# A change to a kernel

A Trainium2 kernel in raw Bass. Each change is traced through the code before it is run; then its result is given, and at the end why.

## The inputs

From the reference program:

~~~python
D_MODEL = 1024
BATCH = 1
SEQ = 2048
DEPTH = 1
CHUNK = 64
N_META = 16
LEAD_PAD = CHUNK - N_META
EPS = 1e-6
MIX_WIDTH = D_MODEL
M_HEADS = 4
M_WIDTH = MIX_WIDTH // 2
M_HEAD_DIM = M_WIDTH // M_HEADS
CONV_K = 4
G_HEADS = 4
G_WIDTH = MIX_WIDTH - M_WIDTH
G_V_DIM = G_WIDTH // G_HEADS
G_K_DIM = G_V_DIM // 2
G_K_WIDTH = G_HEADS * G_K_DIM
G_RANK = 16
G_TAU = 16.0
N_GROUPS = 4
EXPERTS_PER_GROUP = 8
N_EXPERTS = N_GROUPS * EXPERTS_PER_GROUP
TOP_K = 2
D_EXPERT = D_MODEL // 4
EXPERT_BLOCK = 128
IN_SPLITS = (2 * M_WIDTH, M_WIDTH, M_WIDTH, M_HEADS, M_HEADS, G_K_WIDTH, G_K_WIDTH, G_WIDTH, G_WIDTH, G_RANK)
IN_WIDTH = sum(IN_SPLITS)
F32 = jnp.float32
kernel_name = "hybrid_mlstm_gla_hiermoe"
_drawn_inputs = setup_inputs
def setup_inputs(seed: int = 0) -> dict:
    key = jax.random.key(seed)
    ks = jax.random.split(key, 24)
    nrm = lambda k, shape, scale: jax.random.normal(k, shape, F32) * scale
    gains = lambda k, shape: 1.0 + nrm(k, shape, 0.02)
    gate_b = jnp.stack([nrm(ks[6], (DEPTH, M_HEADS), 0.1),
                        jnp.linspace(3.0, 6.0, M_HEADS, dtype=F32) + nrm(ks[7], (DEPTH, M_HEADS), 0.1)], axis=1)
    return {
        "x": nrm(ks[0], (BATCH, SEQ, D_MODEL), 1.0),
        "meta_tokens": nrm(ks[1], (N_META, D_MODEL), 1.0),
        "norm1_g": gains(ks[2], (DEPTH, D_MODEL)),
        "w_in": nrm(ks[3], (DEPTH, D_MODEL, IN_WIDTH), D_MODEL ** -0.5),
        "conv_w": nrm(ks[4], (DEPTH, CONV_K, 2 * M_WIDTH), CONV_K ** -0.5),
        "conv_b": nrm(ks[5], (DEPTH, 2 * M_WIDTH), 0.02),
        "gate_b": gate_b,
        "m_norm_g": gains(ks[8], (DEPTH, M_WIDTH)),
        "a_w2": nrm(ks[9], (DEPTH, G_RANK, G_K_WIDTH), G_RANK ** -0.5),
        "a_b": nrm(ks[10], (DEPTH, G_K_WIDTH), 0.1),
        "g_norm_g": gains(ks[11], (DEPTH, G_WIDTH)),
        "w_out": nrm(ks[12], (DEPTH, MIX_WIDTH, D_MODEL), MIX_WIDTH ** -0.5),
        "norm2_g": gains(ks[13], (DEPTH, D_MODEL)),
        "wr_g": nrm(ks[14], (DEPTH, D_MODEL, N_GROUPS), D_MODEL ** -0.5),
        "br_g": nrm(ks[15], (DEPTH, N_GROUPS), 0.01),
        "wr_e": nrm(ks[16], (DEPTH, D_MODEL, N_EXPERTS), D_MODEL ** -0.5),
        "br_e": nrm(ks[17], (DEPTH, N_EXPERTS), 0.01),
        "w_gate": nrm(ks[18], (DEPTH, N_EXPERTS, D_MODEL, D_EXPERT), D_MODEL ** -0.5),
        "w_up": nrm(ks[19], (DEPTH, N_EXPERTS, D_MODEL, D_EXPERT), D_MODEL ** -0.5),
        "w_down": nrm(ks[20], (DEPTH, N_EXPERTS, D_EXPERT, D_MODEL), D_EXPERT ** -0.5),
        "final_norm_g": gains(ks[21], (D_MODEL,)),
    }
def setup_inputs(seed=0):
    import zlib
    import numpy as np
    out = dict(_drawn_inputs(seed))
    spreads = {}
    factors = {'conv_b': 4.298,
     'm_norm_g': 12.048,
     'g_norm_g': 9.703,
     'br_g': 64.0,
     'br_e': 19.248,
     'final_norm_g': 7.541,
     'norm2_g': 4.149}
    for name, (base, spread) in spreads.items():
        noise = np.random.default_rng([zlib.crc32(name.encode()), seed]).standard_normal(out[name].shape)
        drawn = base * np.exp(spread * noise) if base else spread * noise
        out[name] = __import__('jax').numpy.asarray(drawn.astype(out[name].dtype))
    for name, factor in factors.items():
        out[name] = (out[name] * factor).astype(out[name].dtype)
    return out
~~~

## The kernel

This version passes the check below. Parts that the changes do not touch are left out, as marked.

~~~python
import math
from contextlib import ExitStack
import concourse.bass as bass
from concourse import mybir
D_MODEL, SEQ, N_META = 1024, 2048, 16
EPS = 1e-6
M_HEADS, M_DIM, CONV_K = 4, 128, 4
G_HEADS, G_V, G_K, G_RANK, G_TAU = 4, 128, 64, 16, 16.0
M_WIDTH, G_WIDTH, G_KW = M_HEADS * M_DIM, G_HEADS * G_V, G_HEADS * G_K
N_GROUPS, PER_GROUP = 4, 8
N_EXPERTS = N_GROUPS * PER_GROUP
TOP_K, D_EXPERT = 2, 256
P = 128
KT = D_MODEL // P
CHUNKS = 1 + SEQ // P
# ... lines 16 to 30 left out
S_Q, S_K, S_QKG, S_V, S_O, S_VG, S_GG, S_MISC, S_CODE = [sum(hi - lo for lo, hi in W_SOURCES[:i])
                                                         for i in range(len(W_SOURCES))]
LN_QK = math.log(M_DIM ** -0.5 / 4)
LEVELS = [64, 32, 16, 8, 4, 2, 1]
# ... lines 35 to 60 left out
    if isinstance(index, int):
        return dram[index]
    return dram[bass.ds(index, 1)].rearrange("o p c -> (o p) c")
def place(nc, start, sizes):
    views, pos = {}, 0
    for name, size, dt in sizes:
        views[name] = nc.alloc_sbuf_tensor_at(name, [P, size], dt, offset=start + 4 * pos)[:, :]
        pos += size
    assert pos <= KT * IN_WIDTH
    return views
def router_views(nc, start):
    pairs = [(name + str(p), D_MODEL, dt) for name, dt in (("yT_", F32), ("h_", F32), ("y_hi", F32R), ("y_lo", F32R),
                                                           ("xn2_", F32)) for p in range(2)]
    views = place(nc, start, [("w_lo", KT * D_MODEL, F32R), ("w_hi", KT * D_MODEL, F32R)] + pairs +
# ... lines 75 to 80 stand in the diff
    ctx = ExitStack()
    with ctx:
        def sb(name, shape, dt=F32):
            return ctx.enter_context(nc.sbuf_tensor(name, shape, dt))
        def sem(name):
            return ctx.enter_context(nc.semaphore(name))
        w_in = c_all["region"][:, :].rearrange("p (k n) -> p k n", k=KT)
        a_w2 = sb("a_w2_sb", [G_RANK, G_KW])
        gate_bi = sb("gate_bi", [M_HEADS, 1])
        gate_bf = sb("gate_bf", [M_HEADS, 1])
        x_in = sb("x_in", [P, D_MODEL])
        xn = sb("xn", [P, D_MODEL])
        xss = sb("xss", [P, 1])
        xms = sb("xms", [P, 1])
# ... lines 95 to 111 left out
        cols = sb("cols", [P, 3 * M_HEADS])
# ... lines 113 to 128 left out
        xl = sb("xl", [P, len(LEVELS), 2, P])
        khat = sb("khat", [P, 2 * P])
        aT = sb("aT", [P, G_HEADS, P])
        s_st = sb("s_state", [P, 2, G_V])
        sq = qs[:, :, :].rearrange("p a b -> p (a b)")
        ss8 = sb("ss8", [P, M_HEADS + G_HEADS])
        ms8 = sb("ms8", [P, M_HEADS + G_HEADS])
        rs8 = sb("rs8", [P, M_HEADS + G_HEADS])
        cmask = sb("cmask", [P, P])
        lmask = sb("lmask", [P, len(LEVELS) + 1, P], U8)
        sel = sb("sel", [M_HEADS, M_HEADS, P])
        ones_gk = sb("ones_gk", [P, P])
        y = acc[:, :, :].rearrange("p a b -> p (a b)")
        yT = cth
        lmask_f = em[:, 0, :]
        vrows = em[0:R_ALL, 1, :]
        bank = [ctx.enter_context(nc.psum_tensor(f"bank{i}", [P, 512], F32)) for i in range(8)]
        w_loaded = [sem(f"w_loaded{i}") for i in range(8)]
        vec_loaded, small_loaded = sem("vec_loaded"), sem("small_loaded")
        vec_T, vec_ready = sem("vec_T"), sem("vec_ready")
        consts, masks, consts_v, x_zeroed = sem("consts"), sem("masks"), sem("consts_v"), sem("x_zeroed")
        x_loaded, x_ss, x_rs, xn_ready = sem("x_loaded"), sem("x_ss"), sem("x_rs"), sem("xn_ready")
        xT_ready, xnT_ready = sem("xT_ready"), sem("xnT_ready")
        q_ready, q_out, k_ready, k_out = sem("q_ready"), sem("q_out"), sem("k_ready"), sem("k_out")
        qkg_ready, qkg_out = sem("qkg_ready"), sem("qkg_out")
        v_ready, v_out, o_ready, o_out = sem("v_ready"), sem("v_out"), sem("o_ready"), sem("o_out")
        vg_ready, vg_out = sem("vg_ready"), sem("vg_out")
        gg_ready, gg_tanh, gate_done = sem("gg_ready"), sem("gg_tanh"), sem("gate_done")
        misc_ready, misc_out = sem("misc_ready"), sem("misc_out")
        gT_ready, gates_x, codeT_out = sem("gT_ready"), sem("gates_x"), sem("codeT_out")
        la_ready, gx_ready = sem("la_ready"), sem("gx_ready")
        ln_m, ln_g = sem("ln_m"), sem("ln_g")
        rows_ready, rows_exp = sem("rows_ready"), sem("rows_exp")
# ... lines 162 to 168 left out
        num_ready, h_ready, cu_ready, c_done = sem("num_ready"), sem("h_ready"), sem("cu_ready"), sem("c_done")
# ... lines 170 to 175 left out
        w_out_hi, w_out_lo = sem("w_out_hi"), sem("w_out_lo")
        c_all["mixer_sems"] = range(w_loaded[0].num, w_out_lo.num + 1)
        block = ctx.enter_context(nc.Block())
        N_LOOP = (CHUNKS - 3) // 2
        def chunk_program(eng, mix, before_last=None):
# ... lines 181 to 184 left out
            mix(CHUNKS - 2, (CHUNKS - 2) % 2)
            if before_last:
                before_last()
            mix(CHUNKS - 1, (CHUNKS - 1) % 2)
# ... lines 189 to 192 left out
        def is_last(c):
            return isinstance(c, int) and c == CHUNKS - 1
        @block.sync
        def _(sp):
# ... lines 197 to 209 left out
            for i, (lo, hi) in enumerate(W_SOURCES):
                sp.dma_start(w_in[:, :, pos:pos + hi - lo], w_rows[:, :, lo:hi]).then_inc(w_loaded[min(i, 7)], 16)
                pos += hi - lo
            sp.wait_ge(xn_ready, 1)
            sp.dma_start(x_in[:, :], at(t["x"], 0)).then_inc(x_loaded, 16)
            def mix(c, par):
                if not (isinstance(c, int) and c + 2 >= CHUNKS):
# ... lines 217 to 220 left out
            def before_last():
                sp.wait_ge(misc_ready, CHUNKS)
                w_out = t["w_out"].rearrange("(k p) n -> p k n", p=P)
                raw = views["w_raw"].rearrange("p (k n) -> p k n", k=KT)
                for g in range(2):
                    ks = slice(g * KT // 2, (g + 1) * KT // 2)
                    sp.dma_start(raw[:, ks, :], w_out[:, ks, :]).then_inc(w_out_loaded[g], 16)
                for p in range(2):
                    sp.dma_start(views[f"yT_{p}"], at(t["yT"], 1 + p)).then_inc(c_all["y_loaded"][p], 16)
                    sp.dma_start(views[f"h_{p}"], at(t["x"], p)).then_inc(c_all["x_loaded"][p], 16)
            chunk_program(sp, mix, before_last)
            sp.wait_ge(yT_stored, 16 * CHUNKS)
        @block.gpsimd
        def _(pool):
# ... lines 235 to 257 left out
            for i, half in enumerate(LEVELS):
                size = 2 * half
                m = lmask_f.rearrange("p (b h r) -> p b h r", h=2, r=half)
# ... lines 261 to 265 left out
                link(pool.affine_select(out=lmask_f.rearrange("p (b r) -> p b r", r=size),
                                        in_=lmask_f.rearrange("p (b r) -> p b r", r=size), compare_op=ALU.is_ge,
                                        fill=0.0, base=half - 1, pattern=[[size, P // size], [0, size]],
# ... lines 269 to 276 left out
            def mix(c, par):
                if not (isinstance(c, int) and c + 2 >= CHUNKS):
# ... lines 279 to 285 left out
            def before_last():
                for k in range(KT):
                    at_k = slice(k * D_MODEL, (k + 1) * D_MODEL)
                    pool.wait_ge(w_out_hi, k + 1)
                    pool.tensor_tensor(views["w_lo"][:, at_k], views["w_raw"][:, at_k],
                                       views["w_hi"][:, at_k].bitcast(F32), ALU.subtract).then_inc(w_out_lo, 1)
                pool.wait_ge(w_out_lo, KT)
            chunk_program(pool, mix, before_last)
        @block.scalar
        def _(act):
# ... lines 296 to 300 left out
            def x_norm(m):
# ... lines 302 to 308 left out
                nc.scalar.activation(xn[:, :], x_in[:, :], ACT.Copy, scale=xrs[:, :]).then_inc(xn_ready, 1)
            def out_q(m, par):
                act.wait_ge(q_ready, m + 1)
                nc.scalar.activation(conv_in[par][:, 0:4, CONV_K - 1:], bank[0][:, :].rearrange("p (a b) -> p a b", a=4),
                                     ACT.Copy).then_inc(q_out, 1)
            def out_k(m, par):
                act.wait_ge(k_ready, m + 1)
                nc.scalar.activation(conv_in[par][:, 4:8, CONV_K - 1:], bank[1][:, :].rearrange("p (a b) -> p a b", a=4),
                                     ACT.Copy).then_inc(k_out, 1)
            def out_qkg(m, par):
                act.wait_ge(qkg_ready, m + 1)
                b = bank[0][:, :].rearrange("p (a b) -> p a b", a=4)
                nc.scalar.activation(qg[par][:, :, :], b[:, 0:2, :], ACT.Copy, scale=G_K ** -0.5).then_inc(act_seq, 1)
                n[0] += 1
                nc.scalar.activation(kg[par][:, :, :], b[:, 2:4, :], ACT.Copy).then_inc(qkg_out, 1)
            def out_v(m, par):
                act.wait_ge(v_ready, m + 1)
                nc.scalar.activation(v_aug[par][:, :, 0:M_DIM], bank[1][:, :].rearrange("p (a b) -> p a b", a=4),
                                     ACT.Copy).then_inc(v_out, 1)
            def out_o(m, par):
                act.wait_ge(o_ready, m + 1)
                nc.scalar.activation(o_th[par][:, :], bank[0][:, :], ACT.Tanh, scale=0.5).then_inc(o_out, 1)
            def out_vg(m, par):
                act.wait_ge(vg_ready, m + 1)
                nc.scalar.activation(vg[par][:, :], bank[1][:, :], ACT.Copy).then_inc(vg_out, 1)
# ... lines 334 to 336 left out
            def out_misc(m, par):
                act.wait_ge(misc_ready, m + 1)
                nc.scalar.activation(misc[par][:, :], bank[4][:, 0:MISC], ACT.Copy).then_inc(misc_out, 1)
# ... lines 340 to 344 left out
            def mix(c, par):
                last, nxt = is_last(c), 1 - par
# ... lines 347 to 354 left out
                if not last:
                    link(nc.scalar.activation(conv_in[nxt][:, :, 0:CONV_K - 1], conv_in[par][:, :, P:], ACT.Copy))
# ... lines 357 to 373 left out
                if not last:
# ... lines 375 to 379 left out
                act.wait_ge(cols_ready, c + 1)
                for h in range(M_HEADS):
                    e = nc.scalar.activation(em[:, h, :], em[:, h, :], ACT.Exp, bias=cols[:, h:h + 1])
                    if h < M_HEADS - 1:
                        link(e)
                e.then_inc(em_exp, 1)
                act.wait_ge(kgt_ready, c + 1)
                nc.scalar.activation(khat[:, :], bank[5][:, 0:2 * P], ACT.Copy).then_inc(khat_out, 1)
                if last:
                    for k in range(KT):
                        if k % (KT // 2) == 0:
                            act.wait_ge(w_out_loaded[k // (KT // 2)], 16)
                        w_k = views["w_raw"][:, k * D_MODEL:(k + 1) * D_MODEL]
# ... lines 393 to 398 stand in the diff
                        x_norm(c + 2)
                    out_v(c + 1, nxt)
                act.wait_ge(h_ready, c + 1)
                nc.scalar.activation(sq, y[:, 0:M_WIDTH], ACT.Square).then_inc(sqm_ready, 1)
                if not last:
                    out_o(c + 1, nxt)
                act.wait_ge(og_ready, c + 1)
                for odd in range(2):
                    e = nc.scalar.activation(em[:, odd::2, :], bank[6 + odd][:, 0:2 * P].rearrange("p (a b) -> p a b", a=2),
                                             ACT.Square)
                    if odd == 0:
                        link(e)
                e.then_inc(sqg_ready, 1)
                if not last:
                    out_vg(c + 1, nxt)
                act.wait_ge(yT_ready, c + 1)
                for half in range(2):
                    e = nc.scalar.activation(yT[:, 4 * half:4 * half + 4, :],
                                             bank[2 + half][:, :].rearrange("p (a b) -> p a b", a=4), ACT.Copy)
                    if half == 0:
                        link(e)
                e.then_inc(yT_out, 1)
                if not last:
# ... lines 422 to 431 left out
        def _(pe):
            def channels(dst, col, tiles):
                for i in range(tiles):
                    for k in range(KT):
                        mm = nc.tensor.matmul(dst[:, i * P:(i + 1) * P], w_in[:, k, col + i * P:col + (i + 1) * P],
                                              xnT[:, k, :], start=(k == 0), stop=(k == KT - 1))
                return mm
            def tokens(dst, col, width):
                for k in range(KT):
                    mm = nc.tensor.matmul(dst, xnT[:, k, :], w_in[:, k, col:col + width],
# ... lines 442 to 452 left out
            def p_q(m):
                first(m, 0)
                pe.wait_ge(xnT_ready, m + 1)
                wait(pe, gate_done, m)
                channels(bank[0], S_Q, 4).then_inc(q_ready, 1)
            def p_k(m):
                first(m, 1)
                wait(pe, vg_out, m)
# ... lines 461 to 469 left out
            def p_o(m):
                first(m, 4)
                pe.wait_ge(qkg_out, m + 1)
                tokens(bank[0][:, :], S_O, M_WIDTH).then_inc(o_ready, 1)
# ... lines 474 to 496 left out
            def mix(c, par):
                last = is_last(c)
# ... lines 499 to 503 left out
                wait(pe, h_ready, c)
# ... lines 505 to 508 left out
                if not last:
# ... lines 510 to 527 left out
                if not last:
# ... lines 529 to 539 left out
                if not last:
# ... lines 541 to 545 left out
                for g, (levels, banks) in enumerate(LEVEL_GROUPS):
                    if g >= 2:
                        pe.wait_ge(lvl_done, g - 1)
                    for k, i in enumerate(levels):
                        for h in range(G_HEADS):
                            part = slice(G_K * (h % 2), G_K * (h % 2) + G_K)
                            if i < len(LEVELS):
                                k_side, q_side = xl[part, i, h // 2, :], second(xl[part, i, h // 2, :], i)
                                col = (2 * k + h // 2) * (P // 2)
                                dst = bank[banks[h % 2]][:, col:col + P // 2].rearrange("p (b r) -> p b r", r=LEVELS[i])
                            else:
                                k_side, q_side = kg[par][part, h // 2, :], qg[par][part, h // 2, :]
                                dst = bank[banks[h % 2]][:, (h // 2) * P:(h // 2 + 1) * P]
                            mm = nc.tensor.matmul(dst, k_side, q_side, start=True, stop=True)
                    mm.then_inc(lvl_ready, 1)
                    if g == 1 and not last:
# ... lines 562 to 565 left out
                for h in range(M_HEADS):
                    dst = bank[3 + 2 * (h // 2)][:, (h % 2) * 256:(h % 2) * 256 + M_DIM + 1]
                    nc.tensor.matmul(dst, pT[:, h, :], v_aug[par][:, h, :], start=True, stop=False)
                    mm = nc.tensor.matmul(dst, qs[:, h, :], c_st[:, h, :], start=False, stop=True)
                mm.then_inc(num_ready, 1)
                pe.wait_ge(kw_ready, c + 1)
                for h in range(M_HEADS):
                    dst = bank[4 - 2 * (h // 2)][:, (h % 2) * 256:(h % 2) * 256 + M_DIM + 1]
                    mm = nc.tensor.matmul(dst, kw[:, h, :], v_aug[par][:, h, :], start=True, stop=True)
                mm.then_inc(cu_ready, 1)
                if not last:
                    p_o(c + 1)
                pe.wait_ge(lvl_done, len(LEVEL_GROUPS))
                pe.sem_clear(lvl_done)
                wait(pe, s_done, c)
                for h in range(G_HEADS):
                    part = slice(G_K * (h % 2), G_K * (h % 2) + G_K)
                    dst = bank[6 + h % 2][:, (h // 2) * P:(h // 2 + 1) * P]
                    nc.tensor.matmul(dst, aT[:, h, :], vg[par][:, h * P:(h + 1) * P], start=True, stop=False)
                    mm = nc.tensor.matmul(dst, qi[part, h // 2, :], s_st[part, h // 2, :], start=False, stop=True)
                mm.then_inc(og_ready, 1)
                pe.wait_ge(h_ready, c + 1)
                for j in range(2):
                    mm = nc.tensor.matmul(bank[3][:, j * 2 * P:(j + 1) * 2 * P], khat[:, j * P:(j + 1) * P],
                                          vg[par][:, j * 2 * P:(j + 1) * 2 * P], start=True, stop=True)
# ... lines 591 to 596 stand in the diff
                for k in range(KT):
                    mm = nc.tensor.transpose(bank[2 + k // 4][:, (k % 4) * P:(k % 4 + 1) * P], y[:, k * P:(k + 1) * P],
                                             ident[:, :])
                mm.then_inc(yT_ready, 1)
                if not last:
                    p_gg(c + 1)
                    if not (isinstance(c, int) and c + 2 >= CHUNKS):
                        pe.wait_ge(yT_out, c + 1)
                        x_T(c + 2)
                    p_misc(c + 1)
            chunk_program(pe, mix)
        @block.vector
        def _(v):
            n = [0]
# ... lines 611 to 631 left out
            def out_xT(m):
                v.wait_ge(xT_ready, m + 1)
                wait(v, misc_ready, m)
                for half in range(2):
                    g = vec[:, R_NORM1 + 4 * half:R_NORM1 + 4 * half + 4]
                    e = nc.vector.tensor_tensor(xnT[:, 4 * half:4 * half + 4, :],
                                                bank[2 + half][:, :].rearrange("p (a b) -> p a b", a=4),
                                                g.unsqueeze(2).to_broadcast([P, 4, P]), ALU.mult)
                    if half == 0:
                        step(e)
                e.then_inc(xnT_ready, 1)
            def out_gate(m, par):
                v.wait_ge(gg_tanh, m + 1)
                nc.vector.scalar_tensor_tensor(gate2[par][:, :], gate2[par][:, :], 1.0, bank[0][:, :],
                                               ALU.add, ALU.mult).then_inc(gate_done, 1)
# ... lines 647 to 650 left out
            def mix(c, par):
                last, nxt = is_last(c), 1 - par
# ... lines 653 to 655 left out
                if not last:
# ... lines 657 to 690 left out
                link(nc.vector.scalar_tensor_tensor(rows["lf"][:, :], rows["fg"][:, :], 0.0, rows["l"][:, :],
                                                    ALU.min, ALU.subtract))
# ... lines 693 to 698 left out
                step(nc.vector.tensor_tensor(rows["a"][:, :], rows["ig2"][:, :], rows["b"][:, :], ALU.subtract))
                nc.vector.tensor_tensor(rows["c"][:, :], rows["b"][:, :], m_row[par][:, :],
                                        ALU.subtract).then_inc(rows_ready, 1)
                v.wait_ge(ln_g, c + 1)
                link(nc.vector.scalar_tensor_tensor(gx[:, :, :], gx[:, :, :], 0.0, gl[:, :, :], ALU.min, ALU.subtract))
# ... lines 704 to 710 left out
                for i, half in enumerate(LEVELS):
                    size = 2 * half
                    g = gb[:, :, :].rearrange("p j (b r) -> p j b r", r=size)
                    e = nc.vector.tensor_tensor(xl[:, i, :, :].rearrange("p j (b r) -> p j b r", r=size), g,
                                                g[:, :, :, half - 1:half].to_broadcast([P, 2, P // size, size]),
                                                ALU.subtract)
# ... lines 717 to 723 left out
                nc.vector.tensor_copy(cols[:, :], bank[5][:, 2 * P:2 * P + 3 * M_HEADS]).then_inc(cols_ready, 1)
# ... lines 725 to 732 left out
                nc.vector.tensor_tensor(kw[:, :, :], bank[2][:, :].rearrange("p (a b) -> p a b", a=4),
                                        cols[:, 2 * M_HEADS:].unsqueeze(2).to_broadcast([P, M_HEADS, P]),
                                        ALU.mult).then_inc(kw_ready, 1)
                v.wait_ge(ediff_ready, c + 1)
                for i, half in enumerate(LEVELS):
                    for side, src in ((0, kg), (1, qg)):
                        xv = xl[:, i, :, :].rearrange("p j (b h r) -> p j b h r", h=2, r=half)[:, :, :, side, :]
                        sv = src[par][:, :, :].rearrange("p j (b h r) -> p j b h r", h=2, r=half)[:, :, :, side, :]
# ... lines 741 to 748 left out
                for g, (levels, banks) in enumerate(LEVEL_GROUPS):
                    v.wait_ge(lvl_ready, g + 1)
                    for k, i in enumerate(levels):
                        settle()
                        for odd in range(2):
                            if i < len(LEVELS):
                                dst = second(aT[:, odd::2, :], i)
                                mask = second(lmask[:, i, :], i).unsqueeze(1).to_broadcast([P, 2, P // 2 // LEVELS[i], LEVELS[i]])
                                src = bank[banks[odd]][:, k * P:(k + 1) * P].rearrange("p (a b r) -> p a b r", a=2, r=LEVELS[i])
                            else:
                                dst = aT[:, odd::2, :]
                                mask = lmask[:, i, :].unsqueeze(1).to_broadcast([P, 2, P])
                                src = bank[banks[odd]][:, 0:2 * P].rearrange("p (a b) -> p a b", a=2)
                            e = nc.vector.copy_predicated(dst, mask, src)
                            if i == levels[-1] and odd == 1:
                                e.then_inc(lvl_done, 1)
                            else:
                                step(e)
# ... lines 767 to 772 stand in the diff
                    step(nc.vector.scalar_tensor_tensor(r4[:, 2 * b:2 * b + 2], den[b], -1.0,
                                                        cols[:, M_HEADS + 2 * b:M_HEADS + 2 * b + 2], ALU.mult, ALU.max))
                settle()
                for b in range(2):
                    step(nc.vector.tensor_tensor(r4[:, 2 * b:2 * b + 2], den[b], r4[:, 2 * b:2 * b + 2], ALU.max))
                settle()
                link(nc.vector.reciprocal(ri4[:, :], r4[:, :]))
                for b in range(2):
                    e = nc.vector.tensor_tensor(
                        y[:, b * 256:(b + 1) * 256].rearrange("p (a b) -> p a b", a=2),
                        bank[3 + 2 * b][:, :].rearrange("p (a b) -> p a b", a=2)[:, :, 0:M_DIM],
                        ri4[:, 2 * b:2 * b + 2].unsqueeze(2).to_broadcast([P, 2, M_DIM]), ALU.mult)
                    if b == 0:
                        step(e)
                e.then_inc(h_ready, 1)
# ... lines 788 to 802 left out
                for h in range(G_HEADS):
                    part, j = slice(G_K * (h % 2), G_K * (h % 2) + G_K), h // 2
# ... lines 805 to 810 left out
                v.wait_ge(h_ready, c + 1)
# ... lines 812 to 824 left out
                if not last:
# ... lines 826 to 833 left out
def router_phase(nc, t, c, h_all, logits):
    ctx = ExitStack()
    with ctx:
        def sb(name, shape, dt=F32):
            return ctx.enter_context(nc.sbuf_tensor(name, shape, dt))
        def sem(name):
            return ctx.enter_context(nc.semaphore(name))
        views = c["views"]
        yT, h, y_hi, y_lo = [[views[f"{n}{p}"] for p in range(2)] for n in ("yT_", "h_", "y_hi", "y_lo")]
        xn = [views[f"xn2_{p}"].rearrange("q (k p) -> q k p", k=KT) for p in range(2)]
        sq, zeros = views["squares"], views["zeros"]
        w_hi, w_lo = [views[n].rearrange("p (k n) -> p k n", k=KT) for n in ("w_hi", "w_lo")]
        wr = sb("wr", [P, KT, N_GROUPS + N_EXPERTS])
        br = sb("br", [P, N_GROUPS + N_EXPERTS])
        xT = sb("xn2T", [P, KT, P])
        g2 = sb("g2", [P, D_MODEL])
        iota_i = sb("iota_i", [P, P], I32)
        ss, ms, rs = sb("ss2", [P, 1]), sb("ms2", [P, 1]), sb("rs2", [P, 1])
        bank = [ctx.enter_context(nc.psum_tensor(f"rbank{i}", [P, 512], F32)) for i in range(8)]
# ... lines 853 to 861 stand in the diff
        pool_seq = sem("pool_seq2")
        block = ctx.enter_context(nc.Block())
        def tiles(eng, body):
            with eng.Fori(0, TILES // 2 - 1) as j:
                for p in range(2):
                    body(j * 2 + p, j, p)
            for p in range(2):
                body(TILES - 2 + p, TILES // 2 - 1, p)
        def within(i, ahead):
            return not (isinstance(i, int) and i + ahead >= TILES)
        @block.sync
        def _(sp):
            sp.dma_start(g2[:, :], t["norm2_g"].partition_broadcast(P)).then_inc(g_loaded, 16)
            sp.dma_start(wr[:, :, 0:N_GROUPS], t["wr_g"].rearrange("(p k) n -> p k n", k=KT)).then_inc(r_loaded, 16)
            sp.dma_start(wr[:, :, N_GROUPS:], t["wr_e"].rearrange("(p k) n -> p k n", k=KT)).then_inc(r_loaded, 16)
            sp.dma_start(br[:, 0:N_GROUPS], t["br_g"].partition_broadcast(P)).then_inc(r_loaded, 16)
            sp.dma_start(br[:, N_GROUPS:], t["br_e"].partition_broadcast(P)).then_inc(r_loaded, 16)
            sp.wait_ge(zeroed, 1)
            def body(i, j, p):
                if within(i, 2):
                    sp.wait_ge(y_lo_out, i + 1)
                    sp.dma_start(yT[p], at(t["yT"], i + 3)).then_inc(y_loaded[p], 16)
                sp.wait_ge(xn_ready, i + 1)
                sp.dma_start(at(t["xn2"], i), xn[p].rearrange("q k p -> q (k p)")).then_inc(xn_free[p], 16)
                if within(i, 2):
                    sp.wait_ge(h_kept, i + 1)
# ... lines 888 to 929 left out
        @block.scalar
        def _(act):
            def high(i, j, p):
                act.wait_ge(y_loaded[p], (j + 1) * 16)
                wait(act, o_ready, i - 1)
                wait(act, y_lo_out, i - 1)
                nc.scalar.activation(y_hi[p], yT[p], ACT.Copy).then_inc(y_hi_out, 1)
            def square(i, j, p):
                act.wait_ge(h_ready, i + 1)
                wait(act, rs_ready, i)
                nc.scalar.activation(sq, h[p], ACT.Square, scale=D_MODEL ** -0.5, accum_out=ss[:, :]).then_inc(ss_ready, 1)
            def route(i, j, p):
                for half in range(2):
# ... lines 943 to 950 stand in the diff
                    high(i + 2, j + 1, p)
                route(i, j, p)
                if within(i, 1):
                    square(i + 1, j + p, 1 - p)
# ... lines 955 to 982 stand in the diff
                                             c["ident"][:, :])
                    if k % 4 == 3:
                        mm.then_inc(xT_ready, 1)
                if within(i, 1):
                    project2(i + 1, j + p, 1 - p)
                pe.wait_ge(xT_out, i * 2 + 2)
                pe.wait_ge(lg_free, i + 1)
                for k in range(KT):
# ... lines 991 to 996 stand in the diff
            def low(i, j, p):
                v.wait_ge(y_hi_out, i + 1)
                nc.vector.tensor_tensor(y_lo[p], yT[p], y_hi[p].bitcast(F32), ALU.subtract).then_inc(y_lo_out, 1)
            def residual(i, j, p):
                v.wait_ge(x_loaded[p], (j + 1) * 16)
                v.wait_ge(o1_ready, i + 1)
                nc.vector.tensor_tensor(h[p][:, 0:512], h[p][:, 0:512], bank[2 * p][:, :], ALU.add).then_inc(h1_ready, 1)
                v.wait_ge(o_ready, i + 1)
                nc.vector.tensor_tensor(h[p][:, 512:], h[p][:, 512:], bank[2 * p + 1][:, :], ALU.add).then_inc(h_ready, 1)
            def normed(i, j, p):
                v.wait_ge(rs_ready, i + 1)
                v.wait_ge(h1_ready, i + 1)
                v.wait_ge(h_ready, i + 1)
                v.wait_ge(xn_free[p], j * 16 + 1)
                nc.vector.scalar_tensor_tensor(xn[p], h[p].rearrange("t (p k) -> t k p", k=KT), rs[:, :],
                                               g2[:, :].rearrange("t (p k) -> t k p", k=KT),
                                               ALU.mult, ALU.mult).then_inc(xn_ready, 1)
# ... lines 1014 to 1023 stand in the diff
                if within(i, 2):
                    low(i + 2, j + 1, p)
                if within(i, 1):
                    residual(i + 1, j + p, 1 - p)
                    normed(i + 1, j + p, 1 - p)
                v.wait_ge(lg_ready, i + 1)
                dst = logits[:, i, :] if isinstance(i, int) else logits[:, bass.ds(i, 1), :].rearrange("p o c -> p (o c)")
                nc.vector.tensor_tensor(dst, bank[6][:, 0:N_GROUPS + N_EXPERTS], br[:, :], ALU.add).then_inc(lg_free, 1)
                if within(i, 1):
                    kept(i + 1, j + p, 1 - p)
            tiles(v, body)
            v.wait_ge(lg_free, TILES + 1)
def experts_phase(nc, t, c, h_all, logits):
    ctx = ExitStack()
    with ctx:
        def sb(name, shape, dt=F32):
            return ctx.enter_context(nc.sbuf_tensor(name, shape, dt))
        def sem(name):
            return ctx.enter_context(nc.semaphore(name))
# ... lines 1043 to 1070 left out
        cnt_i = sb("cnt_i", [P, E], I32)
        pad_end = sb("pad_end", [P, E])
        start = sb("start", [P, E])
        blk = xT_all[0:1, :, :].rearrange("p a (b e) -> p (a b) e", e=E)
        exp_f = sb("exp_f", [1, NB])
        exp_i = sb("exp_i", [1, BLOCKS], I32)
        free_i = sb("free_i", [1, E], I32)
        nblk_i = sb("nblk_i", [1, 1], I32)
        pos_hot = xg_all[:, :, :].rearrange("p a (b q) -> p (a b) q", q=P)
        blk_hot = y_all[:, :, :].rearrange("p a (b q) -> p (a b) q", q=NB)
        pos_f = [sb(f"pos_f{i}", [P, NT]) for i in range(2)]
        blk_i = [sb(f"blk_i{i}", [P, NT], I32) for i in range(2)]
        blk_f = [sb(f"blk_f{i}", [P, NT]) for i in range(2)]
        sid = sb("sid", [P, NB + XG], I32)
        cur = [sb(f"cur{r}", [P, 1], I32) for r in range(XG)]
        fsq, gf = xg_all[:, 0, :], xg_all[:, 1, :]
        fss, fms, frs = sb("fss", [P, 1]), sb("fms", [P, 1]), sb("frs", [P, 2])
        bank = [ctx.enter_context(nc.psum_tensor(f"ebank{i}", [P, 512], F32)) for i in range(8)]
        w_loaded = [sem(f"expert_loaded{i}") for i in range(SLOTS)]
        hot_ready, sid_ready, gf_loaded, xg_done = sem("hot_ready"), sem("sid_ready"), sem("gf_loaded"), sem("xg_done")
        tables, oh_ready, rank_ready, exm, exm_done = (sem("tables"), sem("oh_ready"),
                                                                    sem("rank_ready"), sem("exm"), sem("exm_done"))
        sid_out = sem("sid_out")
        xg_loaded = [sem(f"xg_loaded{r}") for r in range(XG)]
        xt_ready, xT_out, gu_ready, sg_ready, h_ready = (sem("xt_ready"), sem("xT_out3"), sem("gu_ready"),
                                                         sem("sg_ready"), sem("h_ready3"))
        ht_ready, hT_out, d_ready, ya_out, yb_out = sem("ht_ready"), sem("hT_out"), sem("d_ready"), sem("ya_out"), sem("yb_out")
        yb_free = [sem(f"yb_free{p}") for p in range(2)]
        got = [sem(f"got{r}") for r in range(RING)]
        sum_ready, fss_ready, frs_ready, o_ready = sem("sum_ready"), sem("fss_ready"), sem("frs_ready"), sem("o_ready3")
        o_stored = [sem(f"o_stored{r}") for r in range(RING)]
        dve_seq, pool_seq = sem("dve_seq3"), sem("pool_seq3")
        block = ctx.enter_context(nc.Block())
        def blocks(eng, body):
            n = eng.value_load(nblk_i[0:1, 0:1], min_val=SEQ * TOP_K // P, max_val=BLOCKS - 3)
# ... lines 1106 to 1115 left out
        def _(sp):
# ... lines 1117 to 1137 left out
            for i in range(NT):
                sp.wait_ge(o_ready, i + 1)
# ... lines 1140 to 1143 left out
        def _(pool):
# ... lines 1145 to 1179 left out
            for i in range(NT):
# ... lines 1181 to 1183 left out
                wait(pool, o_ready, i - 1)
# ... lines 1185 to 1188 left out
        def _(act):
# ... lines 1190 to 1194 left out
            def silu(b, p):
                act.wait_ge(gu_ready, b + 1)
                wait(act, h_ready, b)
                nc.scalar.activation(sg[:, :], bank[2 + p][:, 0:D_EXPERT], ACT.Silu).then_inc(sg_ready, 1)
            silu(0, 0)
            def body(b, j, q):
# ... lines 1201 to 1203 left out
                nc.scalar.activation(hidT[:, :, :], bank[4][:, 0:2 * P].rearrange("p (a b) -> p a b", a=2),
                                     ACT.Copy).then_inc(hT_out, 1)
                act.wait_ge(d_ready, b + 1)
                act.wait_ge(yb_free[1 - p], (j * 2 + q // 2) * 16 + 1)
                nc.scalar.activation(yb[1 - p][:, 0:512], bank[5][:, :], ACT.Copy).then_inc(ya_out, 1)
# ... lines 1209 to 1219 left out
        def _(pe):
# ... lines 1221 to 1254 left out
            def body(b, j, q):
                p = (1 + q) % 2
                gate_up(b, p)
                pe.wait_ge(h_ready, b)
# ... lines 1259 to 1265 left out
                for half in range(2):
                    for i in range(2):
                        w = w_all[:, bass.ds(slot * (3 * KT) + (2 * KT + (i * D_MODEL + half * 512) // D_EXPERT), 2), :]
                        mm = nc.tensor.matmul(bank[5 + half][:, :], hidT[:, i, :], w.rearrange("p o f -> p (o f)"),
# ... lines 1270 to 1273 left out
        def _(v):
# ... lines 1275 to 1295 left out
            TT(gt, lg, mx[0][:, :].unsqueeze(2).to_broadcast([P, NT, G]), ALU.subtract).then_inc(exm, 1)
# ... lines 1297 to 1304 left out
            TT(ex[:, :], mx[2][:, :], mx[1][:, :], ALU.subtract).then_inc(exm, 1)
# ... lines 1306 to 1317 left out
            link(TT(start[:, :], pad_end[:, :], cnt[:, :], ALU.subtract))
# ... lines 1319 to 1354 left out
            def out_x(b, q):
                v.wait_ge(xt_ready, b + 1)
                wait(v, gu_ready, b - 1)
                for half in range(2):
                    e = nc.vector.tensor_copy(xT[q][:, 4 * half:4 * half + 4, :],
                                              bank[half][:, :].rearrange("p (a b) -> p a b", a=4))
                    if half == 0:
                        e.then_inc(dve_seq, 1)
                e.then_inc(xT_out, 1)
            def hidden(b, p):
                v.wait_ge(sg_ready, b + 1)
                TT(hid[p][:, :, :], sg[:, :].rearrange("t (q j) -> t j q", j=2),
                   bank[2 + p][:, D_EXPERT:].rearrange("t (q j) -> t j q", j=2), ALU.mult).then_inc(h_ready, 1)
# ... lines 1368 to 1383 left out
            for i in range(NT):
# ... lines 1385 to 1389 left out
                if i:
                    finish(nc, v, gf, sums, frs, frs_ready, o_ready, sum_ready, i - 1)
            finish(nc, v, gf, sums, frs, frs_ready, o_ready, sum_ready, NT - 1)
def finish(nc, v, gf, sums, frs, frs_ready, o_ready, sum_ready, i):
    a = sums[:, i % RING, 0:D_MODEL]
    v.wait_ge(frs_ready, i + 1)
    v.wait_ge(sum_ready, i + 1)
    nc.vector.scalar_tensor_tensor(a, a, frs[:, i % 2:i % 2 + 1], gf, ALU.mult, ALU.mult).then_inc(o_ready, 1)
def build(nc, t):
    t = dict(t)
    t["yT"] = nc.dram_tensor("yT_dram", (CHUNKS, P, D_MODEL), F32).ap()
    t["xn2"] = nc.dram_tensor("xn2_dram", (TILES, P, D_MODEL), F32).ap()
    t["y_slots"] = nc.dram_tensor("y_slots", (NB, P, D_MODEL), F32).ap()
    ctx = ExitStack()
    with ctx:
        def sb(name, shape, dt=F32):
            return ctx.enter_context(nc.sbuf_tensor(name, shape, dt))
        c = {"vec": sb("vec", [P, R_ALL]), "ident": sb("ident", [P, P]), "mhalf": sb("mhalf", [P, M_HEADS + G_HEADS]),
             "eps_col": sb("eps_col", [P, 1])}
        start = -(-nc.sbuf_base // 32) * 32
        c.update({"region": sb("region", [P, KT * IN_WIDTH]), "views": router_views(nc, start)})
# ... lines 1411 to 1416 stand in the diff
        c["zero"], c["zero_i"] = sb("zero", [P, 1]), sb("zero_i", [P, 1], I32)
        c["tri"], c["ones"] = sb("tri", [P, P]), sb("ones", [P, P])
        c["iota_e"], c["iota_g"] = sb("iota_e", [P, N_EXPERTS]), sb("iota_g", [P, N_GROUPS])
        c["iota_b"], c["iota_p"] = sb("iota_b", [P, NB]), sb("iota_p", [P, P])
        c["tok"] = sb("tok", [P, TILES])
        router_phase(nc, t, c, h_all, logits)
        experts_phase(nc, t, c, h_all, logits)
_WEIGHTS = ["norm1_g", "w_in", "conv_w", "conv_b", "gate_b", "m_norm_g", "a_w2", "a_b", "g_norm_g", "w_out", "norm2_g",
            "wr_g", "br_g", "wr_e", "br_e", "w_gate", "w_up", "w_down"]
_ROWS = {"norm1_g", "conv_b", "m_norm_g", "a_b", "g_norm_g", "norm2_g", "br_g", "br_e"}
def kernel(**inputs):
    import concourse.bacc as bacc
    import numpy as np
    from concourse.bass_utils import run_bass_kernel_spmd
# ... lines 1431 to 1444 left out
~~~

## The check

Each version is built for the chip and then run in the instruction-level simulator with its race detector on. The run must end, and the outputs must be finite and agree with the reference within bounds. A version can fail by a data race, a semaphore race, a deadlock, NaN or inf, wrong values, a read of memory that it has not written, or a refusal by the build. The simulator fills memory that was never written with NaN and refuses most reads of bytes that still belong to an earlier tile. The race detector takes semaphore waits and drains, with what follows from them, as order. Queue order serves between TensorE's matmuls and transposes, except in the row-tile case below; on another engine it does not order a compute instruction's write after an earlier compute instruction's read, whatever the distance. It also counts as data races, when nothing orders them, two engines on one PSUM bank and 32-partition quadrant, reads included; two matmuls from different row tiles of one tiling mode into one bank and quadrant; and two Pool instructions in which different Q7 cores both read or both write the same 16 partitions, the cores being counted from each operand's start partition. A wait on an engine's compute instruction covers its earlier compute instructions. Most reads of SBUF or PSUM bytes last written under another tensor's name are refused, padding included.

## Change 1, to the kernel above

~~~diff
--- before.py
+++ after.py
@@ -75,6 +75,14 @@
                   [("squares", D_MODEL, F32), ("zeros", D_MODEL, F32)])
     views.update(place(nc, start, [("w_raw", KT * D_MODEL, F32)]))
     return views
+def project_half(nc, dst, y_hi, y_lo, w_hi, w_lo, half):
+    cols = slice(half * 512, half * 512 + 512)
+    for k in range(KT):
+        hi, lo = y_hi[:, k * P:(k + 1) * P], y_lo[:, k * P:(k + 1) * P]
+        nc.tensor.matmul(dst, hi, w_hi[:, k, cols], start=(k == 0), stop=False)
+        nc.tensor.matmul(dst, hi, w_lo[:, k, cols], start=False, stop=False)
+        mm = nc.tensor.matmul(dst, lo, w_hi[:, k, cols], start=False, stop=(k == KT - 1))
+    return mm
 def mixer_phase(nc, t, c_all):
     vec, ident, mhalf, eps_col = c_all["vec"], c_all["ident"], c_all["mhalf"], c_all["eps_col"]
     views = c_all["views"]
@@ -393,6 +401,9 @@
                         link(nc.scalar.activation(w_k, w_k, ACT.Copy, scale=vec[:, R_MG + k:R_MG + k + 1]))
                         nc.scalar.activation(views["w_hi"][:, k * D_MODEL:(k + 1) * D_MODEL], w_k,
                                              ACT.Copy).then_inc(w_out_hi, 1)
+                    for p in range(2):
+                        act.wait_ge(c_all["y_loaded"][p], 16)
+                        nc.scalar.activation(views[f"y_hi{p}"], views[f"yT_{p}"], ACT.Copy).then_inc(c_all["y_hi_out"], 1)
                 if not last:
                     out_qkg(c + 1, nxt)
                     if not (isinstance(c, int) and c + 2 >= CHUNKS):
@@ -591,6 +602,15 @@
                 mm.then_inc(su_ready, 1)
                 if not last:
                     p_vg(c + 1)
+                if last:
+                    pe.wait_ge(w_out_lo, KT)
+                    pe.wait_ge(c_all["y_lo_out"], 1)
+                    pe.wait_ge(gate_done, CHUNKS)
+                    pe.wait_ge(vg_out, CHUNKS)
+                    w_hi, w_lo = [views[w].rearrange("p (k n) -> p k n", k=KT) for w in ("w_hi", "w_lo")]
+                    for half in range(2):
+                        project_half(nc, bank[half][:, :], views["y_hi0"], views["y_lo0"], w_hi, w_lo,
+                                     half).then_inc(c_all["o1_ready" if half == 0 else "o_ready"], 1)
                 pe.wait_ge(y_ready, c + 1)
                 pe.wait_ge(c_done, c + 1)
                 pe.wait_ge(s_done, c + 1)
@@ -767,6 +787,11 @@
                     if g < len(LEVEL_GROUPS) - 1:
                         v.wait_ge(lvl_done, g + 1)
                 v.sem_clear(lvl_ready)
+                if last:
+                    for p in range(2):
+                        v.wait_ge(c_all["y_hi_out"], p + 1)
+                        nc.vector.tensor_tensor(views[f"y_lo{p}"], views[f"yT_{p}"], views[f"y_hi{p}"].bitcast(F32),
+                                                ALU.subtract).then_inc(c_all["y_lo_out"], 1)
                 v.wait_ge(num_ready, c + 1)
                 den = [bank[3 + 2 * b][:, :].rearrange("p (a b) -> p a b", a=2)[:, :, M_DIM] for b in range(2)]
                 for b in range(2):
@@ -853,9 +878,8 @@
         y_loaded, x_loaded = c["y_loaded"], c["x_loaded"]
         r_loaded, g_loaded, zeroed, zeros_stored = sem("wr_loaded"), sem("g2_loaded"), sem("zeroed"), sem("zeros_stored")
         xn_free = [sem(f"xn2_free{p}") for p in range(2)]
-        y_hi_out, y_lo_out = sem("y_hi_out"), sem("y_lo_out")
-        o1_ready, o_ready, h1_ready, h_ready, h_kept = (sem("o1_ready"), sem("o2_ready"), sem("h1_ready"), sem("h2_ready"),
-                                                        sem("h2_kept"))
+        y_hi_out, y_lo_out, o1_ready, o_ready = c["y_hi_out"], c["y_lo_out"], c["o1_ready"], c["o_ready"]
+        h1_ready, h_ready, h_kept = sem("h1_ready"), sem("h2_ready"), sem("h2_kept")
         ss_ready, rs_ready, xn_ready = sem("ss2_ready"), sem("rs2_ready"), sem("xn2_ready")
         xT_ready, xT_out, lg_ready = sem("x2T_ready"), sem("x2T_out"), sem("lg_ready")
         lg_free = sem("lg_free")
@@ -943,8 +967,6 @@
                     act.wait_ge(xT_ready, i * 2 + (half + 1))
                     nc.scalar.activation(xT[:, 4 * half:4 * half + 4, :],
                                          bank[4 + half][:, :].rearrange("p (a b) -> p a b", a=4), ACT.Copy).then_inc(xT_out, 1)
-            high(0, 0, 0)
-            high(1, 0, 1)
             square(0, 0, 0)
             def body(i, j, p):
                 if within(i, 2):
@@ -955,28 +977,14 @@
             tiles(act, body)
         @block.tensor
         def _(pe):
-            pe.wait_ge(r_loaded, 64)
             pe.sem_inc(lg_free, 1)
-            def project(i, j, p, half):
-                for k in range(KT):
-                    cols = slice(half * 512, half * 512 + 512)
-                    hi, lo = y_hi[p][:, k * P:(k + 1) * P], y_lo[p][:, k * P:(k + 1) * P]
-                    dst = bank[2 * p + half][:, :]
-                    nc.tensor.matmul(dst, hi, w_hi[:, k, cols], start=(k == 0), stop=False)
-                    nc.tensor.matmul(dst, hi, w_lo[:, k, cols], start=False, stop=False)
-                    mm = nc.tensor.matmul(dst, lo, w_hi[:, k, cols], start=False, stop=(k == KT - 1))
-                return mm
             def project1(i, j, p):
                 pe.wait_ge(y_lo_out, i + 1)
                 wait(pe, h_ready, i - 1)
-                project(i, j, p, 0).then_inc(o1_ready, 1)
+                project_half(nc, bank[2 * p][:, :], y_hi[p], y_lo[p], w_hi, w_lo, 0).then_inc(o1_ready, 1)
             def project2(i, j, p):
-                project(i, j, p, 1).then_inc(o_ready, 1)
-            project1(0, 0, 0)
-            project2(0, 0, 0)
+                project_half(nc, bank[2 * p + 1][:, :], y_hi[p], y_lo[p], w_hi, w_lo, 1).then_inc(o_ready, 1)
             def body(i, j, p):
-                if within(i, 1):
-                    project1(i + 1, j + p, 1 - p)
                 pe.wait_ge(xn_ready, i + 1)
                 for k in range(KT):
                     mm = nc.tensor.transpose(bank[4 + k // 4][:, (k % 4) * P:(k % 4 + 1) * P], xn[p][:, k, :],
@@ -991,6 +999,10 @@
                     mm = nc.tensor.matmul(bank[6][:, 0:N_GROUPS + N_EXPERTS], xT[:, k, :], wr[:, k, :],
                                           start=(k == 0), stop=(k == KT - 1))
                 mm.then_inc(lg_ready, 1)
+                if within(i, 2):
+                    project1(i + 2, j + 1, p)
+            project1(1, 0, 1)
+            pe.wait_ge(r_loaded, 64)
             tiles(pe, body)
         @block.vector
         def _(v):
@@ -1014,10 +1026,8 @@
             def kept(i, j, p):
                 dst = h_all[:, i, :] if isinstance(i, int) else h_all[:, bass.ds(i, 1), :].rearrange("p o c -> p (o c)")
                 nc.vector.tensor_tensor(dst, h[p], c["zero"][:, 0:1].to_broadcast([P, D_MODEL]), ALU.add).then_inc(h_kept, 1)
-            low(0, 0, 0)
-            low(1, 0, 1)
+            residual(0, 0, 0)
             v.wait_ge(g_loaded, 16)
-            residual(0, 0, 0)
             normed(0, 0, 0)
             kept(0, 0, 0)
             def body(i, j, p):
@@ -1411,6 +1421,8 @@
         assert nc.sbuf_base >= start + 4 * KT * IN_WIDTH
         for name in ("y_loaded", "x_loaded"):
             c[name] = [ctx.enter_context(nc.semaphore(f"{name}_router{p}")) for p in range(2)]
+        for name in ("y_hi_out", "y_lo_out", "o1_ready", "o_ready"):
+            c[name] = ctx.enter_context(nc.semaphore(f"{name}_router"))
         mixer_phase(nc, t, c)
         h_all = sb("h_all", [P, TILES, D_MODEL])
         logits = sb("logits", [P, TILES, N_GROUPS + N_EXPERTS])
~~~

### Trace

1. The diff, hunk by hunk.
- Hunk 1: new helper `project_half`, 24 matmuls into `dst`.
- Hunk 2: last mixer chunk, ScalarE: waits `y_loaded[p]` ≥ 16, copies `yT_p` to `y_hi{p}`, increments `y_hi_out`.
- Hunk 3: last mixer chunk, TensorE: tile 0 projected into mixer `bank[0]` and `bank[1]`; increments `o1_ready`, `o_ready` of `c_all`.
- Hunk 4: last mixer chunk, VectorE: writes `y_lo{p}`, increments `y_lo_out`.
- Hunk 5: router takes these four semaphores from `c`.
- Hunk 6: router ScalarE loses `high(0,0,0)`, `high(1,0,1)`.
- Hunk 7: router TensorE loses the tile-0 projection, the in-body `project1(i + 1)` and the first `r_loaded` wait.
- Hunk 8: `project1(i + 2, j + 1, p)` at the body's end; `project1(1, 0, 1)` and the `r_loaded` wait before the loop.
- Hunk 9: router VectorE loses two `low` calls; `residual(0,0,0)` moves above the `g_loaded` wait.
- Hunk 10: four semaphores allocated in `build`, before the mixer.

2. Mixer ScalarE. `yT_p` arrives by the `before_last` DMA with `y_loaded[p]` += 16, and the copy waits for 16. The views overlay `w_in`. The DMA follows `sp.wait_ge(misc_ready, CHUNKS)`; `p_misc(c + 1)` is the final call of chunk 15 on TensorE, and a wait on it covers the earlier `w_in` reads. So the `y_hi` writes follow the last `w_in` read. Offsets in floats: `w_lo` 0–8192, `w_hi` 8192–16384, pairs from 16384; `w_raw` lies over `w_lo` only. No overlap with `y_hi`.

3. Mixer VectorE. `v.wait_ge(y_hi_out, p + 1)` covers the read of `y_hi{p}` and, through ScalarE's wait, the load of `yT_p`. Both SBUF inputs start at partition 0. The operands and dtypes are those of the router's `low`.

4. Cycle in the last chunk? ScalarE's new block follows `em_exp`, `khat_out` and the `w_hi` copies; it needs only DMAs issued after chunk 15's `p_misc`. VectorE's new wait sits after the level loop and before `num_ready`; ScalarE needs `cols_ready` and `kgt_ready` to get there. `cols_ready` is raised at line 724, before the loop. The raise of `kgt_ready` is left out; it precedes `khat`, which TensorE reads later. TensorE's new waits come after `su_ready`: `w_out_lo` ≥ 8 comes from Pool's `before_last`, which needs only `w_out_hi`; `y_lo_out` ≥ 1 comes before VectorE's `h_ready`, which TensorE has already waited on. No printed wait points backwards.

5. Mixer banks 0 and 1. CHUNKS = 1 + 2048/128 = 17. The last printed readers are `out_gate` on bank 0 (`gate_done`) and `out_vg` on bank 1 (`vg_out`), one increment per m = 0..16, so both reach 17, during chunk 15. `out_gate` waits `gg_tanh`, covering ScalarE's read. `LEVEL_GROUPS` is left out; any level use of these banks is covered by `pe.wait_ge(lvl_done, len(LEVEL_GROUPS))`. Each half is 512 fp32 columns, one bank, `start` on k = 0. `w_hi` and `w_lo` are covered by `w_out_lo` ≥ 8, since Pool waited on `w_out_hi`. After the insertion the last chunk writes only banks 2 and 3, so the result in banks 0 and 1 stays intact.

6. Router semaphore counts. On entry: `y_hi_out` = 2, `y_lo_out` = 2, `o1_ready` = 1, `o_ready` = 1. The new semaphores are allocated before `w_loaded[0]`, outside `mixer_sems`.
- ScalarE body 0: `high(2, 1, 0)` waits `y_loaded[0]` ≥ 32, `o_ready` ≥ 1, `y_lo_out` ≥ 1; raises `y_hi_out` to 3.
- VectorE `low(2)` waits `y_hi_out` ≥ 3; `y_lo_out` becomes 3.
- TensorE `project1(1, 0, 1)`: `y_lo_out` ≥ 2, bank 2, `o1_ready` = 2. Body 0: `project2(1)` into bank 3, `o_ready` = 2; then `project1(2, 1, 0)` waits `y_lo_out` ≥ 3 and `h_ready` ≥ 1, writes bank 0.
- Middle, body 7 (p = 1): `project2(8)` into bank 1, `project1(9)` into bank 2 after `h_ready` ≥ 8, the residual of tile 7.
- End: body 13 gives `project1(15)`, body 14 `project2(15)`, body 15 neither. Each counter ends at 16.
The wait `h_ready` ≥ i − 1 covers the second add of `residual(i − 2)` and the earlier first add, so both banks of the parity are free. The counts agree with the old ones.

7. Router cycle? Body 0: TensorE ends on `y_lo_out` ≥ 3. VectorE issues `low(2)` first in its body; it needs `high(2)`, which needs SP's load of `yT[0]`, behind `zeroed` and `y_lo_out` ≥ 1. In body 1, `high(3)` waits `o_ready` ≥ 2, raised in TensorE body 0. `residual(2)` in VectorE body 1 needs `o1_ready` ≥ 3 (end of TensorE body 0) and `o_ready` ≥ 3 (`project2(2)`, after `xn_ready` ≥ 2 from VectorE body 0). Every chain resolves. `wr` is still behind `r_loaded` ≥ 64, now placed just before `tiles`.

8. The moved producer of tile 0: under which name are the bytes written? The mixer allocates `nc.psum_tensor(f"bank{i}", ...)` inside its own `ExitStack`, and hunk 3 writes `bank[half]`, that is `bank0` and `bank1`. The router allocates `nc.psum_tensor(f"rbank{i}", ...)`, new tensors. Its first VectorE instruction is now `residual(0, 0, 0)`:
`nc.vector.tensor_tensor(h[p][:, 0:512], h[p][:, 0:512], bank[2 * p][:, :], ALU.add)`, reading `rbank0`, then `rbank1`.
Who writes `rbank0` before that? Hunk 7 removed `project1(0, 0, 0)`, the only such writer, and `project2(0, 0, 0)`, which wrote `rbank1`. `project1(1, 0, 1)` writes `rbank2`. The next write of `rbank0` is `project1(2, 1, 0)`, which waits `h_ready` ≥ 1, raised by this very residual. The waits `x_loaded[0]` ≥ 16, `o1_ready` ≥ 1 and `o_ready` ≥ 1 are met on entry, so the read is reached. If `rbank0` occupies the same bank as `bank0` (both phases allocate eight banks in order), the bytes were last written under the name `bank0`; otherwise they hold another mixer tensor's data. In both cases the check refuses the read, on every schedule.

9. The SBUF moves do not share this fault: `y_hi{p}`, `y_lo{p}`, `yT_p`, `h_p` are the same `views` objects in both phases, and each is written under its own name before it is read.

10. Removed waits. `low(0)`/`low(1)` carried VectorE's waits on `y_hi_out`; `project1(0)` carried `y_lo_out` ≥ 1. SP's reload of `yT[0]` still waits `y_lo_out` ≥ 1. `low(2)` overwrites `y_lo0` after `high(2)`, which waited `o_ready` ≥ 1, covering the mixer's reads. These waits are met by increments from the earlier block; what ordering the block boundary adds is not printed.

11. Weighing. The build should accept the kernel: operands match existing forms and four semaphores merely move. The mixer additions are ordered and free of cycles on the printed lines. The fault that is certain is step 8: the router's first VectorE instruction reads `rbank0`, never written under that name. It comes before any in-loop access of the router. A race in left-out mixer lines is possible but unsupported. The forecast is a refused read of bytes that belong to another tensor.

Verdict before the run: it reads memory that it has not written, or goes out of bounds (chance of passing: 9 in 100).

### Result

The version read memory that it had not written, or went out of bounds.

~~~text
RuntimeError: Attempt to read data for psum tensor rbank0 (id: 9) accessed memory that's potentially conflicting with
  - bank0 (line 153, 
~~~

## Why change 1 failed

Another version passed the same check. Against the failing version:

~~~diff
--- before.py
+++ after.py
@@ -150,7 +150,7 @@
         yT = cth
         lmask_f = em[:, 0, :]
         vrows = em[0:R_ALL, 1, :]
-        bank = [ctx.enter_context(nc.psum_tensor(f"bank{i}", [P, 512], F32)) for i in range(8)]
+        bank = c_all["bank"]
         w_loaded = [sem(f"w_loaded{i}") for i in range(8)]
         vec_loaded, small_loaded = sem("vec_loaded"), sem("small_loaded")
         vec_T, vec_ready = sem("vec_T"), sem("vec_ready")
@@ -874,7 +874,7 @@
         g2 = sb("g2", [P, D_MODEL])
         iota_i = sb("iota_i", [P, P], I32)
         ss, ms, rs = sb("ss2", [P, 1]), sb("ms2", [P, 1]), sb("rs2", [P, 1])
-        bank = [ctx.enter_context(nc.psum_tensor(f"rbank{i}", [P, 512], F32)) for i in range(8)]
+        bank = c["bank"]
         y_loaded, x_loaded = c["y_loaded"], c["x_loaded"]
         r_loaded, g_loaded, zeroed, zeros_stored = sem("wr_loaded"), sem("g2_loaded"), sem("zeroed"), sem("zeros_stored")
         xn_free = [sem(f"xn2_free{p}") for p in range(2)]
@@ -1095,7 +1095,7 @@
         cur = [sb(f"cur{r}", [P, 1], I32) for r in range(XG)]
         fsq, gf = xg_all[:, 0, :], xg_all[:, 1, :]
         fss, fms, frs = sb("fss", [P, 1]), sb("fms", [P, 1]), sb("frs", [P, 2])
-        bank = [ctx.enter_context(nc.psum_tensor(f"ebank{i}", [P, 512], F32)) for i in range(8)]
+        bank = c["bank"]
         w_loaded = [sem(f"expert_loaded{i}") for i in range(SLOTS)]
         hot_ready, sid_ready, gf_loaded, xg_done = sem("hot_ready"), sem("sid_ready"), sem("gf_loaded"), sem("xg_done")
         tables, oh_ready, rank_ready, exm, exm_done = (sem("tables"), sem("oh_ready"),
@@ -1419,6 +1419,7 @@
         start = -(-nc.sbuf_base // 32) * 32
         c.update({"region": sb("region", [P, KT * IN_WIDTH]), "views": router_views(nc, start)})
         assert nc.sbuf_base >= start + 4 * KT * IN_WIDTH
+        c["bank"] = [ctx.enter_context(nc.psum_tensor(f"bank{i}", [P, 512], F32)) for i in range(8)]
         for name in ("y_loaded", "x_loaded"):
             c[name] = [ctx.enter_context(nc.semaphore(f"{name}_router{p}")) for p in range(2)]
         for name in ("y_hi_out", "y_lo_out", "o1_ready", "o_ready"):
~~~

The change moves tile 0's projection into the mixer's last chunk, where `project_half(nc, bank[half][:, :], ...)` writes the tensors made by `nc.psum_tensor(f"bank{i}", ...)`. The router makes its own `rbank{i}`. Its first VectorE call, `residual(0, 0, 0)`, reads `bank[2 * p][:, :]` with p = 0, which is `rbank0`.

In the passing kernel `project1(0, 0, 0)` and `project2(0, 0, 0)` wrote `rbank0` and `rbank1` first. The change deletes both. The next writer, `project1(2, 1, 0)`, waits `h_ready` ≥ 1, which this residual raises. The rule is the check's: most reads of bytes last written under another tensor's name are refused, and this one was. The message names both tensors, `rbank0` and `bank0`; the reading instruction is not printed, and is likely that first add.

The repair allocates `c["bank"]` once in `build`, and mixer and router both take it. Writer and reader become one tensor, so the hand-over no longer depends on two allocations landing on one address: a cure.

On a chip (not run) the data would likely be right. The message shows the two tensors overlapping, `o1_ready` and `o_ready` order the read, and the Trainium skill's "PSUM — Partial Sum Buffer" says nothing resets PSUM data within a process.

On a chip. Only the checker objects to this; by the code and the pages no harm to the result on a chip follows (not run).

The trace in hindsight. Step 8 decided it: it set the mixer's `bank{i}` against the router's `rbank{i}`, found the removed writers, and showed that the next writer waits on the residual itself. One clause of step 11 goes too far: "It comes before any in-loop access of the router" does not follow from the printed lines. SP's body 0 loads `yT[0]` behind only `zeroed` ≥ 1, whose raise is left out, and `y_lo_out` ≥ 1, which is met on entry, so nothing printed puts that load after the residual. The verdict does not rest on that clause. The message settles step 8's open branch: `rbank0` overlaps `bank0`. The passing version keeps the new waits and counts, so in the simulator it settles the cycle doubts of steps 4 and 7 and the block-boundary doubt of step 10. Step 4 rested on the left-out raise of `kgt_ready`, step 5 on the left-out `LEVEL_GROUPS` and the prologue calls behind the count 17, and step 11's build forecast on a guess. The trace named no second fault.

To carry over. When a matmul moves into an earlier phase and its PSUM result is read in a later one, check that writer and reader use the same `psum_tensor` object. Banks allocated per phase are different tensors even at the same index.
